# A change to a kernel

A Trainium2 kernel in Tile for eight cores. Each change is traced through the code before it is run; then its result is given, and at the end why.

## The inputs

From the reference program:

~~~python
D_MODEL = 1024
BATCH = 1
SEQ = 4096
DEPTH = 1
CHUNK = 64
Q_BLOCK = 128
FOX_HEADS = 8
FOX_HEAD_DIM = 64
FOX_WIDTH = FOX_HEADS * FOX_HEAD_DIM
RET_HEADS = 4
RET_HEAD_DIM = 128
RET_WIDTH = RET_HEADS * RET_HEAD_DIM
D_MIX = FOX_WIDTH + RET_WIDTH
SPLIT_SIZES = [FOX_WIDTH, FOX_WIDTH, FOX_WIDTH, FOX_WIDTH, FOX_HEADS, RET_WIDTH, RET_WIDTH, RET_WIDTH, RET_WIDTH]
D_IN = sum(SPLIT_SIZES)
ROPE_BASE = 10000.0
NORM_EPS = 1e-6
GN_EPS = 1e-5
kernel_name = "hybrid_fox_retention_block"
_drawn_inputs = setup_float32
def setup_float32(seed: int = 0) -> dict:
    key = jax.random.key(0)
    kx, kg1, kin, kfb, kout, kg2 = jax.random.split(key, 6)
    x = jax.random.normal(kx, (BATCH, SEQ, D_MODEL), jnp.float32)
    pre_norm_gain = 1.0 + 0.02 * jax.random.normal(kg1, (DEPTH, D_MODEL), jnp.float32)
    w_in = jax.random.normal(kin, (DEPTH, D_MODEL, D_IN), jnp.float32) * (D_MODEL ** -0.5)
    fox_forget_bias = jnp.linspace(1.0, 6.0, FOX_HEADS, dtype=jnp.float32)[None, :] + 0.01 * jax.random.normal(kfb, (DEPTH, FOX_HEADS), jnp.float32)
    w_out = jax.random.normal(kout, (DEPTH, D_MIX, D_MODEL), jnp.float32) * (D_MIX ** -0.5)
    post_norm_gain = 1.0 + 0.02 * jax.random.normal(kg2, (DEPTH, D_MODEL), jnp.float32)
    return {"x": x, "pre_norm_gain": pre_norm_gain, "w_in": w_in, "fox_forget_bias": fox_forget_bias, "w_out": w_out, "post_norm_gain": post_norm_gain}
def setup_float32(seed=0):
    import zlib
    import numpy as np
    out = dict(_drawn_inputs(seed))
    spreads = {}
    factors = {}
    for name, (base, spread) in spreads.items():
        noise = np.random.default_rng([zlib.crc32(name.encode()), seed]).standard_normal(out[name].shape)
        drawn = base * np.exp(spread * noise) if base else spread * noise
        out[name] = __import__('jax').numpy.asarray(drawn.astype(out[name].dtype))
    for name, factor in factors.items():
        out[name] = (out[name] * factor).astype(out[name].dtype)
    return out
def setup_inputs():
    return {k: jnp.asarray(v).astype(jnp.bfloat16) for k, v in setup_float32(0).items()}
~~~

## The kernel

This version passes the check below.

~~~python
import numpy as np
import ml_dtypes
import concourse.bass as bass
import concourse.tile as tile
from concourse import mybir
from concourse.kernels.custom_comms.mesh import (
    tile_mesh_allgather_device,
    tile_mesh_alltoall_device,
)
BF = mybir.dt.bfloat16
F32 = mybir.dt.float32
ACT = mybir.ActivationFunctionType
ALU = mybir.AluOpType
AX = mybir.AxisListType
GROUPS = [list(range(8))]
NP_BF = ml_dtypes.bfloat16
AXES = ("core_a", "core_b", "hbm")
VW = 70
def input_shard_spec():
    return {"x": (None, AXES, None)}
def _tables():
    lg = np.log1p(-np.exp(np.linspace(np.log(1.0 / 32), np.log(1.0 / 512), 4)))
    inv = 1.0 / (10000.0 ** (np.arange(64) / 64.0))
    ang = np.arange(4096)[:, None] * inv[None, :]
    cos, sin = np.cos(ang), np.sin(ang)
    rope = np.stack([cos, -sin, sin], 1).reshape(8, 4, 128, 3, 64).transpose(0, 2, 1, 3, 4)
    rope = np.ascontiguousarray(rope.reshape(8, 128, 768)).astype(NP_BF)
    i = np.arange(128)
    sc = 128.0 ** -0.5
    dec = np.zeros((128, 4, 4, 128))
    for h in range(4):
        for d in range(4):
            m = np.exp(lg[h] * np.abs(128 * d + i[None, :] - i[:, None]))
            if d == 0:
                m = m * ((i[:, None] // 64) <= (i[None, :] // 64))
            dec[:, h, d, :] = m * sc
    dec = dec.reshape(128, 2048).astype(NP_BF)
    loc = np.arange(512)
    qdec = np.exp(lg[:, None] * (loc[None, :] + 1.0))
    qdec = np.broadcast_to(qdec.reshape(1, 2048), (128, 2048)).astype(NP_BF)
    kdec = np.exp(lg[None, None, :] * (511.0 - (np.arange(4)[None, :, None] * 128 + i[:, None, None]))) * sc
    kdec = kdec.reshape(128, 16).astype(np.float32)
    wst = np.zeros((8, 8, 4))
    for r in range(8):
        for s in range(r):
            wst[r, s] = np.exp(lg * 512.0 * (r - 1 - s))
    wst = np.broadcast_to(wst.reshape(8, 1, 32), (8, 128, 32)).astype(np.float32)
    tri = (i[:, None] <= i[None, :]).astype(NP_BF)
    ident = np.eye(128).astype(NP_BF)
    neg = np.where(i[:, None] > i[None, :], -1e30, 0.0).astype(NP_BF)
    ones = np.ones((128, 128)).astype(NP_BF)
    blk = np.zeros((128, 2))
    blk[:64, 0] = 1
    blk[64:, 1] = 1
    cst = np.concatenate([tri, ident, neg, ones, blk.astype(NP_BF)], axis=1)
    return rope, dec, np.ascontiguousarray(qdec), kdec, np.ascontiguousarray(wst), cst
def kernel(tc, ins, outs):
    nc = tc.nc
    out = outs[0]
    rope_np, dec_np, qdec_np, kdec_np, wst_np, cst_np = _tables()
    rope_d = nc.inline_tensor(rope_np, name="ropetab")
    dec_d = nc.inline_tensor(dec_np, name="dectab")
    qdec_d = nc.inline_tensor(qdec_np, name="qdectab")
    kdec_d = nc.inline_tensor(kdec_np, name="kdectab")
    wst_d = nc.inline_tensor(wst_np, name="wsttab")
    cst_d = nc.inline_tensor(cst_np, name="csttab")
    x = ins["x"][0]
    w_in = ins["w_in"][0].rearrange("(k p) c -> p k c", p=128)
    w_out = ins["w_out"][0].rearrange("(k p) c -> p k c", p=128)
    pid = nc.sync.partition_id()
    from contextlib import ExitStack
    with ExitStack() as es:
        cp = es.enter_context(tc.sbuf_pool(name="const", bufs=1))
        wk = es.enter_context(tc.sbuf_pool(name="work", bufs=2))
        pp = es.enter_context(tc.sbuf_pool(name="pt", bufs=3))
        ps_s = es.enter_context(tc.psum_pool(name="ps_s", bufs=2))
        ps_a = es.enter_context(tc.psum_pool(name="ps_a", bufs=1))
        ps_g = es.enter_context(tc.psum_pool(name="ps_g", bufs=2))
        def T(name, shape, dt=BF, tag="", bufs=None):
            return cp.tile(shape, dt, name=name, tag=tag or name, bufs=bufs)
        xin = T("xin", [128, 4, 1024])
        for t in range(4):
            (nc.sync if t % 2 == 0 else nc.scalar).dma_start(out=xin[:, t, :], in_=x[t * 128:(t + 1) * 128, :])
        g1b = T("g1b", [128, 1024])
        nc.gpsimd.dma_start(out=g1b[:], in_=ins["pre_norm_gain"][0:1, :].partition_broadcast(128) if False else ins["pre_norm_gain"][0:1, :].broadcast_to([128, 1024]))
        cst = T("cst", [128, 514])
        nc.gpsimd.dma_start(out=cst[:], in_=cst_d[:, :])
        tri, ident, neg, ones, blk = cst[:, 0:128], cst[:, 128:256], cst[:, 256:384], cst[:, 384:512], cst[:, 512:514]
        def wload(name, c0, n, eng):
            t = T(name, [128, 8, n], tag="w" if n == 512 else "", bufs=4 if n == 512 else None)
            eng.dma_start(out=t[:], in_=w_in[:, :, c0:c0 + n])
            return t
        wfk = wload("wfk", 512, 512, nc.sync)
        wfq = wload("wfq", 0, 512, nc.sync)
        wfv = wload("wfv", 1024, 512, nc.sync)
        wff = wload("wff", 2048, 8, nc.gpsimd)
        fbb = T("fbb", [128, 8])
        nc.gpsimd.dma_start(out=fbb[:], in_=ins["fox_forget_bias"][0:1, :].broadcast_to([128, 8]))
        wrk = wload("wrk", 2568, 512, nc.sync)
        wrv = wload("wrv", 3080, 512, nc.sync)
        wrq = wload("wrq", 2056, 512, nc.sync)
        wfz = wload("wfz", 1536, 512, nc.sync)
        wrz = wload("wrz", 3592, 512, nc.sync)
        rope = T("rope", [128, 4, 3, 64])
        nc.sync.dma_start(out=rope[:], in_=rope_d[bass.ds(pid, 1)].rearrange("o p (t c d) -> p (o t) c d", t=4, c=3))
        wst = T("wst", [128, 8, 4], F32)
        nc.sync.dma_start(out=wst[:], in_=wst_d[bass.ds(pid, 1)].rearrange("o p (r h) -> p (o r) h", r=8))
        dec = T("dec", [128, 4, 512])
        nc.sync.dma_start(out=dec[:], in_=dec_d[:, :].rearrange("p (h c) -> p h c", h=4))
        qdec = T("qdec", [128, 4, 512])
        nc.sync.dma_start(out=qdec[:], in_=qdec_d[:, :].rearrange("p (h c) -> p h c", h=4))
        kdec = T("kdec", [128, 4, 4], F32)
        nc.sync.dma_start(out=kdec[:], in_=kdec_d[:, :].rearrange("p (t h) -> p t h", t=4))
        wo = T("wo", [128, 8, 1024])
        nc.sync.dma_start(out=wo[:], in_=w_out)
        g2b = T("g2b", [128, 1024])
        nc.sync.dma_start(out=g2b[:], in_=ins["post_norm_gain"][0:1, :].broadcast_to([128, 1024]))
        mhalf = T("mhalf", [128, 16], F32)
        nc.vector.memset(mhalf[:], -0.5)
        def rsqrt(o, i, n):
            nc.gpsimd.tensor_tensor(out=o, in0=i, in1=mhalf[:, 0:n], op=ALU.pow)
        xT = T("xT", [128, 8, 512])
        for t in range(4):
            sq = wk.tile([128, 1024], BF, name="sq", bufs=1)
            ssq = wk.tile([128, 1], F32, name="ssq")
            nc.scalar.activation(sq[:], xin[:, t, :], ACT.Square, accum_out=ssq[:])
            ms = wk.tile([128, 1], F32, name="ms")
            nc.vector.tensor_scalar(ms[:], ssq[:], 1.0 / 1024, 1e-6, op0=ALU.mult, op1=ALU.add)
            rstd = wk.tile([128, 1], F32, name="rstd")
            rsqrt(rstd[:], ms[:], 1)
            xs = wk.tile([128, 1024], BF, name="xs")
            nc.vector.scalar_tensor_tensor(out=xs[:], in0=xin[:, t, :], scalar=rstd[:], in1=g1b[:], op0=ALU.mult, op1=ALU.mult)
            pt = ps_g.tile([128, 8, 128], BF, name="g")
            for k in range(8):
                nc.tensor.transpose(pt[:, k, :], xs[:, k * 128:(k + 1) * 128], ident)
            if t % 2 == 0:
                nc.scalar.copy(out=xT[:, :, t * 128:(t + 1) * 128], in_=pt[:])
            else:
                nc.vector.tensor_copy(out=xT[:, :, t * 128:(t + 1) * 128], in_=pt[:])
        qk_send = T("qk_send", [64, 2, 8, 512], tag="big")
        QT = T("QT", [66, 8, 512])
        KT = T("KT", [66, 8, 512])
        nc.vector.memset(KT[64:66, :, :], 1.0)
        qs_prod = T("prod", [128, 3, 4, 512], tag="p12")
        for which, w in ((1, wfk), (0, wfq)):
            for m in range(4):
                p = ps_g.tile([128, 512], F32, name="g")
                for k in range(8):
                    nc.tensor.matmul(p[:], lhsT=w[:, k, m * 128:(m + 1) * 128], rhs=xT[:, k, :], start=(k == 0), stop=(k == 7))
                sc = 1.0 if which else 0.125
                nc.scalar.activation(qk_send[:, which, 2 * m, :], p[0:64, :], ACT.Copy, scale=sc)
                nc.vector.tensor_scalar(qk_send[:, which, 2 * m + 1, :], p[64:128, :], sc, None, op0=ALU.mult)
            tile_mesh_alltoall_device(tc, (KT if which else QT)[0:64], qk_send[:, which], replica_groups=GROUPS)
        for m in range(4):
            for e in range(2):
                h = 2 * m + e
                for kind, (a, b) in enumerate(((0, 1), (0, 0), (1, 1))):
                    nc.vector.tensor_tensor(out=qs_prod[64 * e:64 * e + 64, kind, m, :], in0=qk_send[:, a, h, :], in1=qk_send[:, b, h, :], op=ALU.mult)
        v_send = T("v_send", [128, 8, 4, VW], tag="vsz")
        nc.vector.memset(v_send[:, :, :, 64:65], 1.0)
        pf = ps_a.tile([128, 4, 8], F32, name="acc0")
        nc.vector.memset(pf[:], 0.0)
        for t in range(4):
            for k in range(8):
                nc.tensor.matmul(pf[:, t, :], lhsT=xT[:, k, t * 128:(t + 1) * 128], rhs=wff[:, k, :], start=False, stop=(k == 7), skip_group_check=True)
        for t in range(4):
            p = ps_g.tile([128, 512], F32, name="g")
            for k in range(8):
                nc.tensor.matmul(p[:], lhsT=xT[:, k, t * 128:(t + 1) * 128], rhs=wfv[:, k, :], start=(k == 0), stop=(k == 7))
            nc.scalar.copy(out=v_send[:, :, t, 0:64], in_=p[:].rearrange("p (h d) -> p h d", h=8))
        fl = T("fl", [128, 4, 8], F32)
        nc.vector.tensor_tensor(out=fl[:], in0=pf[:], in1=fbb[:].unsqueeze(1).broadcast_to([128, 4, 8]), op=ALU.add)
        fa = T("fa", [128, 32], F32)
        flf = fl[:].rearrange("p t h -> p (t h)")
        nc.scalar.activation(fa[:], flf, ACT.Abs)
        fe = T("fe", [128, 32], F32)
        nc.scalar.activation(fe[:], fa[:], ACT.Exp, scale=-1.0)
        fln = T("fln", [128, 32], F32)
        nc.scalar.activation(fln[:], fe[:], ACT.Ln, bias=1.0)
        logf = T("logf", [128, 4, 8], F32)
        nc.vector.scalar_tensor_tensor(out=logf[:].rearrange("p t h -> p (t h)"), in0=flf, scalar=0.0, in1=fln[:], op0=ALU.min, op1=ALU.subtract)
        lf_th = logf[:].rearrange("p t h -> p h t")
        nc.vector.tensor_copy(out=v_send[:, :, :, 68], in_=lf_th)
        nc.vector.tensor_tensor(out=v_send[:, :, :, 69], in0=lf_th, in1=v_send[:, :, :, 68], op=ALU.subtract)
        pn = ps_a.tile([128, 3, 4, 8], F32, name="acc1")
        for kind in range(3):
            for t in range(4):
                for m in range(4):
                    nc.tensor.matmul(pn[:, kind, t, 2 * m:2 * m + 2], lhsT=qs_prod[:, kind, m, t * 128:(t + 1) * 128], rhs=blk, start=True, stop=True, skip_group_check=True)
        for kind in range(3):
            nc.vector.tensor_copy(out=v_send[:, :, :, 65 + kind], in_=pn[:, kind].rearrange("p t h -> p h t"))
        Vr = T("Vr", [128, 32, VW])
        tile_mesh_alltoall_device(tc, Vr[:].rearrange("p (r t) c -> p r (t c)", r=8), v_send[:].rearrange("p r t c -> p r (t c)"), replica_groups=GROUPS)
        pc = ps_g.tile([128, 2, 32], F32, name="g")
        nc.vector.memset(pc[:], 0.0)
        for a, m in ((0, tri), (1, ones)):
            for c in (68, 69):
                nc.tensor.matmul(pc[:, a, :], lhsT=m, rhs=Vr[:, :, c], start=False, stop=(c == 69), skip_group_check=True)
        cc = T("cc", [128, 2, 32], F32)
        nc.vector.tensor_copy(out=cc[:], in_=pc[:])
        one32 = T("one32", [128, 32], F32)
        nc.vector.memset(one32[:], 1.0)
        incl = T("incl", [128, 32], F32)
        nc.vector.tensor_tensor_scan(out=incl[:], data0=one32[:], data1=cc[:, 1, :], initial=0.0, op0=ALU.mult, op1=ALU.add)
        cg = T("cg", [128, 32], F32)
        nc.vector.tensor_tensor(out=cg[:], in0=incl[:], in1=cc[:, 1, :], op=ALU.subtract)
        nc.vector.tensor_tensor(out=cg[:], in0=cg[:], in1=cc[:, 0, :], op=ALU.add)
        negc = T("negc", [128, 32], F32)
        nc.vector.tensor_scalar(negc[:], cg[:], -1.0, None, op0=ALU.mult)
        rr = T("rr", [128, 32], F32)
        nc.vector.tensor_tensor(out=rr[:], in0=cg[:], in1=Vr[:, :, 65], op=ALU.subtract)
        hl = T("hl", [128, 2, 32])
        nc.vector.tensor_copy(out=hl[:, 0, :], in_=rr[:])
        nc.vector.tensor_tensor(out=hl[:, 1, :], in0=rr[:], in1=hl[:, 0, :], op=ALU.subtract)
        pr = ps_g.tile([64, 128], BF, name="g")
        nc.tensor.transpose(pr[:], hl[:].rearrange("p a j -> p (a j)"), ident)
        rows = T("rows", [64, 128])
        nc.vector.tensor_copy(out=rows[:], in_=pr[:])
        for a in range(2):
            (nc.sync if a == 0 else nc.scalar).dma_start(
                out=QT[64 + a:65 + a].rearrange("o r (t i) -> o (r t) i", t=4),
                in_=rows[32 * a:32 * a + 32, :])
        o_recvs = []
        for b in range(4):
            acc0 = ps_a.tile([128, 4, 65], F32, name="acc0")
            acc1 = ps_a.tile([128, 4, 65], F32, name="acc1")
            nc.vector.memset(acc0[:], 0.0)
            nc.vector.memset(acc1[:], 0.0)
            accs = (acc0, acc1)
            for rj in range(8):
                for tj in range(4):
                    j = 4 * rj + tj
                    rm = rj if tj <= b else rj + 1
                    if rm > 7:
                        continue
                    st = ps_s.tile([128, 2, 512], F32, name="st")
                    lhs = KT[:, rj, tj * 128:(tj + 1) * 128]
                    for hf in range(2):
                        r0, r1 = max(rm, 4 * hf), 4 * hf + 4
                        if r0 >= r1:
                            continue
                        diag = tj == b and r0 <= rj < r1
                        nc.tensor.matmul(st[:, hf, (r0 - 4 * hf) * 128:512], lhsT=lhs, rhs=QT[:, r0:r1, b * 128:(b + 1) * 128], start=True, stop=not diag, skip_group_check=True)
                        if diag:
                            nc.tensor.matmul(st[:, hf, (rj - 4 * hf) * 128:(rj - 4 * hf + 1) * 128], lhsT=ident, rhs=neg, start=False, stop=True, skip_group_check=True)
                    P = pp.tile([128, 1024], BF, name="P")
                    nc.scalar.activation(P[:, rm * 128:1024], st[:].rearrange("p a c -> p (a c)")[:, rm * 128:1024], ACT.Exp, bias=negc[:, j:j + 1])
                    for r in range(rm, 8):
                        nc.tensor.matmul(accs[r // 4][:, r % 4, :], lhsT=P[:, r * 128:(r + 1) * 128], rhs=Vr[:, j, 0:65], start=False, stop=(j == 4 * r + b), skip_group_check=True)
            o_send = wk.tile([128, 8, 64], BF, name="o_send")
            for hf in range(2):
                rec = wk.tile([128, 4], F32, name="rec")
                nc.vector.reciprocal(rec[:], accs[hf][:, :, 64])
                nc.vector.tensor_tensor(out=o_send[:, 4 * hf:4 * hf + 4, :], in0=accs[hf][:, :, 0:64], in1=rec[:].unsqueeze(2).broadcast_to([128, 4, 64]), op=ALU.mult)
            o_recv = T(f"o_recv{b}", [128, 8, 64])
            tile_mesh_alltoall_device(tc, o_recv[:], o_send[:], replica_groups=GROUPS)
            o_recvs.append(o_recv)
        def proj_nat(w, t):
            p = ps_g.tile([128, 512], F32, name="g")
            for k in range(8):
                nc.tensor.matmul(p[:], lhsT=xT[:, k, t * 128:(t + 1) * 128], rhs=w[:, k, :], start=(k == 0), stop=(k == 7))
            return p
        def gate(w, name):
            g = T(name, [128, 4, 512], tag="kdz" if name == "szr" else "vsz")
            for t in range(4):
                p = proj_nat(w, t)
                th = wk.tile([128, 512], BF, name="th")
                nc.scalar.activation(th[:], p[:], ACT.Tanh, scale=0.5)
                nc.vector.scalar_tensor_tensor(out=g[:, t, :], in0=th[:], scalar=1.0, in1=p[:], op0=ALU.add, op1=ALU.mult)
            return g
        qT = T("qT", [128, 4, 512])
        kT = T("kT", [128, 4, 512])
        kd = T("kd", [128, 4, 512], tag="kdz")
        rv = T("rv", [128, 4, 512])
        for which, w in ((1, wrk), (0, wrq)):
            for t in range(4):
                p = proj_nat(w, t)
                p4 = p[:].rearrange("p (h c d) -> p h c d", h=4, c=2)
                a = wk.tile([128, 4, 2, 64], BF, name="rota")
                bb = wk.tile([128, 4, 2, 64], BF, name="rotb")
                for c in range(2):
                    nc.vector.tensor_tensor(out=a[:, :, c, :], in0=p4[:, :, c, :], in1=rope[:, t, 0:1, :].broadcast_to([128, 4, 64]), op=ALU.mult)
                    nc.vector.tensor_tensor(out=bb[:, :, c, :], in0=p4[:, :, 1 - c, :], in1=rope[:, t, 1 + c:2 + c, :].broadcast_to([128, 4, 64]), op=ALU.mult)
                rot = wk.tile([128, 512], BF, name="rot")
                nc.vector.tensor_tensor(out=rot[:], in0=a[:].rearrange("p h c d -> p (h c d)"), in1=bb[:].rearrange("p h c d -> p (h c d)"), op=ALU.add)
                if which:
                    nc.vector.tensor_tensor(out=kd[:, t, :].rearrange("p (h d) -> p h d", h=4), in0=rot[:].rearrange("p (h d) -> p h d", h=4), in1=kdec[:, t, :].unsqueeze(2).broadcast_to([128, 4, 128]), op=ALU.mult)
                pt = ps_g.tile([128, 4, 128], BF, name="g")
                for h in range(4):
                    nc.tensor.transpose(pt[:, h, :], rot[:, h * 128:(h + 1) * 128], ident)
                nc.vector.tensor_copy(out=(kT if which else qT)[:, :, t * 128:(t + 1) * 128], in_=pt[:])
            if which:
                for t in range(4):
                    p = proj_nat(wrv, t)
                    nc.vector.tensor_copy(out=rv[:, t, :], in_=p[:])
                pe = ps_g.tile([128, 4, 128], F32, name="g")
                nc.vector.memset(pe[:], 0.0)
                for t in range(4):
                    for h in range(4):
                        nc.tensor.matmul(pe[:, h, :], lhsT=kd[:, t, h * 128:(h + 1) * 128], rhs=rv[:, t, h * 128:(h + 1) * 128], start=False, stop=(t == 3), skip_group_check=True)
                e_send = T("e_send", [128, 512])
                nc.vector.tensor_copy(out=e_send[:], in_=pe[:].rearrange("p h d -> p (h d)"))
                e_all = T("e_all", [128, 8, 512], tag="w", bufs=4)
                tile_mesh_allgather_device(tc, e_all[:], e_send[:], "R p f -> S p R f", replica_groups=GROUPS)
        qg = T("qg", [128, 4, 512])
        nc.vector.tensor_tensor(out=qg[:], in0=qT[:], in1=qdec[:], op=ALU.mult)
        ew = e_all
        nc.vector.tensor_tensor(out=ew[:].rearrange("p r (h d) -> p (r h) d", h=4), in0=e_all[:].rearrange("p r (h d) -> p (r h) d", h=4), in1=wst[:].rearrange("p r h -> p (r h)").unsqueeze(2).broadcast_to([128, 32, 128]), op=ALU.mult)
        for n in (4, 2, 1):
            nc.vector.tensor_tensor(out=ew[:, 0:n, :], in0=ew[:, 0:n, :], in1=ew[:, n:2 * n, :], op=ALU.add)
        scd = T("scd", [128, 4, 1280], tag="p12")
        soff = (0, 512, 896, 1152)
        for h in range(4):
            for a in range(4):
                n = (4 - a) * 128
                p = ps_g.tile([128, 512], F32, name="g")
                nc.tensor.matmul(p[:, 0:n], lhsT=kT[:, h, a * 128:(a + 1) * 128], rhs=qT[:, h, a * 128:512], start=True, stop=True)
                nc.vector.tensor_tensor(out=scd[:, h, soff[a]:soff[a] + n], in0=p[:, 0:n], in1=dec[:, h, 0:n], op=ALU.mult)
        szr = gate(wrz, "szr")
        szf = gate(wfz, "szf")
        mixT = T("mixT", [128, 8, 512], tag="w", bufs=4)
        for t in range(4):
            p = ps_g.tile([128, 4, 128], F32, name="g")
            nc.vector.memset(p[:], 0.0)
            for h in range(4):
                for a in range(t + 1):
                    nc.tensor.matmul(p[:, h, :], lhsT=scd[:, h, soff[a] + (t - a) * 128:soff[a] + (t - a + 1) * 128], rhs=rv[:, a, h * 128:(h + 1) * 128], start=False, stop=False, skip_group_check=True)
                nc.tensor.matmul(p[:, h, :], lhsT=qg[:, h, t * 128:(t + 1) * 128], rhs=ew[:, 0, h * 128:(h + 1) * 128], start=False, stop=True, skip_group_check=True)
            oret = wk.tile([128, 4, 128], F32, name="oret")
            nc.vector.tensor_copy(out=oret[:], in_=p[:])
            st6 = wk.tile([128, 4, 6], F32, name="st6")
            mv = wk.tile([128, 4, 2], F32, name="mv")
            for h in range(4):
                nc.vector.bn_stats(st6[:, h, :], oret[:, h, :])
                nc.vector.bn_aggr(mv[:, h, :], st6[:, h, :])
            ve = wk.tile([128, 4], F32, name="ve")
            nc.vector.tensor_scalar(ve[:], mv[:, :, 1], 1.0, 1e-5, op0=ALU.mult, op1=ALU.add)
            rs = wk.tile([128, 4], F32, name="rs")
            rsqrt(rs[:], ve[:], 4)
            on = wk.tile([128, 512], BF, name="on")
            for h in range(4):
                nc.vector.tensor_scalar(on[:, h * 128:(h + 1) * 128], oret[:, h, :], mv[:, h, 0:1], rs[:, h:h + 1], op0=ALU.subtract, op1=ALU.mult)
            mr = wk.tile([128, 512], BF, name="mr")
            nc.vector.scalar_tensor_tensor(out=mr[:], in0=on[:], scalar=0.5, in1=szr[:, t, :], op0=ALU.mult, op1=ALU.mult)
            pt = ps_g.tile([128, 4, 128], BF, name="g")
            for h in range(4):
                nc.tensor.transpose(pt[:, h, :], mr[:, h * 128:(h + 1) * 128], ident)
            nc.vector.tensor_copy(out=mixT[:, 4:8, t * 128:(t + 1) * 128], in_=pt[:])
        for t in range(4):
            mf = wk.tile([128, 512], BF, name="mr")
            nc.vector.scalar_tensor_tensor(out=mf[:], in0=o_recvs[t][:].rearrange("p h d -> p (h d)"), scalar=0.5, in1=szf[:, t, :], op0=ALU.mult, op1=ALU.mult)
            pt = ps_g.tile([128, 4, 128], BF, name="g")
            for h in range(4):
                nc.tensor.transpose(pt[:, h, :], mf[:, h * 128:(h + 1) * 128], ident)
            nc.vector.tensor_copy(out=mixT[:, 0:4, t * 128:(t + 1) * 128], in_=pt[:])
            ph = []
            ss2 = wk.tile([128, 2], F32, name="ss2")
            for n in range(2):
                p = ps_g.tile([128, 512], F32, name="g")
                for e in (4, 5, 6, 7, 0, 1, 2, 3):
                    nc.tensor.matmul(p[:], lhsT=mixT[:, e, t * 128:(t + 1) * 128], rhs=wo[:, e, n * 512:(n + 1) * 512], start=(e == 4), stop=(e == 3))
                sq = wk.tile([128, 512], BF, name="sq", bufs=1)
                nc.scalar.activation(sq[:], p[:], ACT.Square, accum_out=ss2[:, n:n + 1])
                ph.append(p)
            ms = wk.tile([128, 1], F32, name="ms")
            nc.vector.tensor_tensor(out=ms[:], in0=ss2[:, 0:1], in1=ss2[:, 1:2], op=ALU.add)
            nc.vector.tensor_scalar(ms[:], ms[:], 1.0 / 1024, 1e-6, op0=ALU.mult, op1=ALU.add)
            rstd = wk.tile([128, 1], F32, name="rstd")
            rsqrt(rstd[:], ms[:], 1)
            y = wk.tile([128, 1024], BF, name="y")
            for n in range(2):
                yt = wk.tile([128, 512], F32, name="yt", bufs=1)
                s = slice(n * 512, (n + 1) * 512)
                nc.vector.scalar_tensor_tensor(out=yt[:], in0=ph[n][:], scalar=rstd[:], in1=g2b[:, s], op0=ALU.mult, op1=ALU.mult)
                nc.vector.tensor_tensor(out=y[:, s], in0=yt[:], in1=xin[:, t, s], op=ALU.add)
            y_all = T("y_all", [128, 8, 1024], tag="big")
            tile_mesh_allgather_device(tc, y_all[:], y[:], "R p f -> S p R f", replica_groups=GROUPS)
            ov = out[0].rearrange("(r t p) d -> t p r d", r=8, t=4)
            nc.sync.dma_start(out=ov[t], in_=y_all[:])
~~~

## The check

Each version is built for the chip and then run in the instruction-level simulator with its race detector on. The run must end, and the outputs must be finite and agree with the reference within bounds. A version can fail by a data race, a semaphore race, a deadlock, NaN or inf, wrong values, a read of memory that it has not written, or a refusal by the build. The simulator fills memory that was never written with NaN and refuses most reads of bytes that still belong to an earlier tile. Tile gives a tile its slot at its first write; tiles of one tag take their slots in the order in which the code first writes them, while other ready work may be reordered; a deadlock over slots is found when the kernel is built. The race detector takes semaphore waits and drains, with what follows from them, as order. Queue order serves between TensorE's matmuls and transposes, except in the row-tile case below; on another engine it does not order a compute instruction's write after an earlier compute instruction's read, whatever the distance. It also counts as data races, when nothing orders them, two engines on one PSUM bank and 32-partition quadrant, reads included; two matmuls from different row tiles of one tiling mode into one bank and quadrant; and two Pool instructions in which different Q7 cores both read or both write the same 16 partitions, the cores being counted from each operand's start partition. A wait on an engine's compute instruction covers its earlier compute instructions. Most reads of SBUF or PSUM bytes last written under another tensor's name are refused, padding included.

## Change 1, to the kernel above

~~~diff
--- before.py
+++ after.py
@@ -15,7 +15,7 @@
 GROUPS = [list(range(8))]
 NP_BF = ml_dtypes.bfloat16
 AXES = ("core_a", "core_b", "hbm")
-VW = 70
+VW = 68
 def input_shard_spec():
     return {"x": (None, AXES, None)}
 def _tables():
@@ -82,35 +82,35 @@
         for t in range(4):
             (nc.sync if t % 2 == 0 else nc.scalar).dma_start(out=xin[:, t, :], in_=x[t * 128:(t + 1) * 128, :])
         g1b = T("g1b", [128, 1024])
-        nc.gpsimd.dma_start(out=g1b[:], in_=ins["pre_norm_gain"][0:1, :].partition_broadcast(128) if False else ins["pre_norm_gain"][0:1, :].broadcast_to([128, 1024]))
+        nc.sync.dma_start(out=g1b[:], in_=ins["pre_norm_gain"][0:1, :].broadcast_to([128, 1024]))
         cst = T("cst", [128, 514])
-        nc.gpsimd.dma_start(out=cst[:], in_=cst_d[:, :])
-        tri, ident, neg, ones, blk = cst[:, 0:128], cst[:, 128:256], cst[:, 256:384], cst[:, 384:512], cst[:, 512:514]
+        nc.scalar.dma_start(out=cst[:], in_=cst_d[:, :])
+        tri, ident, neg, ones = cst[:, 0:128], cst[:, 128:256], cst[:, 256:384], cst[:, 384:512]
         def wload(name, c0, n, eng):
             t = T(name, [128, 8, n], tag="w" if n == 512 else "", bufs=4 if n == 512 else None)
             eng.dma_start(out=t[:], in_=w_in[:, :, c0:c0 + n])
             return t
-        wfk = wload("wfk", 512, 512, nc.sync)
-        wfq = wload("wfq", 0, 512, nc.sync)
         wfv = wload("wfv", 1024, 512, nc.sync)
         wff = wload("wff", 2048, 8, nc.gpsimd)
         fbb = T("fbb", [128, 8])
         nc.gpsimd.dma_start(out=fbb[:], in_=ins["fox_forget_bias"][0:1, :].broadcast_to([128, 8]))
+        wfk = wload("wfk", 512, 512, nc.sync)
+        wfq = wload("wfq", 0, 512, nc.sync)
         wrk = wload("wrk", 2568, 512, nc.sync)
+        rope = T("rope", [128, 4, 3, 64])
+        nc.sync.dma_start(out=rope[:], in_=rope_d[bass.ds(pid, 1)].rearrange("o p (t c d) -> p (o t) c d", t=4, c=3))
+        kdec = T("kdec", [128, 4, 4], F32)
+        nc.sync.dma_start(out=kdec[:], in_=kdec_d[:, :].rearrange("p (t h) -> p t h", t=4))
+        wst = T("wst", [128, 8, 4], F32)
+        nc.sync.dma_start(out=wst[:], in_=wst_d[bass.ds(pid, 1)].rearrange("o p (r h) -> p (o r) h", r=8))
         wrv = wload("wrv", 3080, 512, nc.sync)
         wrq = wload("wrq", 2056, 512, nc.sync)
-        wfz = wload("wfz", 1536, 512, nc.sync)
-        wrz = wload("wrz", 3592, 512, nc.sync)
-        rope = T("rope", [128, 4, 3, 64])
-        nc.sync.dma_start(out=rope[:], in_=rope_d[bass.ds(pid, 1)].rearrange("o p (t c d) -> p (o t) c d", t=4, c=3))
-        wst = T("wst", [128, 8, 4], F32)
-        nc.sync.dma_start(out=wst[:], in_=wst_d[bass.ds(pid, 1)].rearrange("o p (r h) -> p (o r) h", r=8))
         dec = T("dec", [128, 4, 512])
         nc.sync.dma_start(out=dec[:], in_=dec_d[:, :].rearrange("p (h c) -> p h c", h=4))
         qdec = T("qdec", [128, 4, 512])
         nc.sync.dma_start(out=qdec[:], in_=qdec_d[:, :].rearrange("p (h c) -> p h c", h=4))
-        kdec = T("kdec", [128, 4, 4], F32)
-        nc.sync.dma_start(out=kdec[:], in_=kdec_d[:, :].rearrange("p (t h) -> p t h", t=4))
+        wfz = wload("wfz", 1536, 512, nc.sync)
+        wrz = wload("wrz", 3592, 512, nc.sync)
         wo = T("wo", [128, 8, 1024])
         nc.sync.dma_start(out=wo[:], in_=w_out)
         g2b = T("g2b", [128, 1024])
@@ -121,9 +121,13 @@
             nc.gpsimd.tensor_tensor(out=o, in0=i, in1=mhalf[:, 0:n], op=ALU.pow)
         xT = T("xT", [128, 8, 512])
         for t in range(4):
-            sq = wk.tile([128, 1024], BF, name="sq", bufs=1)
             ssq = wk.tile([128, 1], F32, name="ssq")
-            nc.scalar.activation(sq[:], xin[:, t, :], ACT.Square, accum_out=ssq[:])
+            if t % 2 == 0:
+                sq = wk.tile([128, 1024], BF, name="sq", bufs=1)
+                nc.scalar.activation(sq[:], xin[:, t, :], ACT.Square, accum_out=ssq[:])
+            else:
+                sqv = wk.tile([128, 1024], BF, name="y")
+                nc.vector.scalar_tensor_tensor(out=sqv[:], in0=xin[:, t, :], scalar=1.0, in1=xin[:, t, :], op0=ALU.mult, op1=ALU.mult, accum_out=ssq[:])
             ms = wk.tile([128, 1], F32, name="ms")
             nc.vector.tensor_scalar(ms[:], ssq[:], 1.0 / 1024, 1e-6, op0=ALU.mult, op1=ALU.add)
             rstd = wk.tile([128, 1], F32, name="rstd")
@@ -133,41 +137,27 @@
             pt = ps_g.tile([128, 8, 128], BF, name="g")
             for k in range(8):
                 nc.tensor.transpose(pt[:, k, :], xs[:, k * 128:(k + 1) * 128], ident)
-            if t % 2 == 0:
+            if t < 3:
                 nc.scalar.copy(out=xT[:, :, t * 128:(t + 1) * 128], in_=pt[:])
             else:
                 nc.vector.tensor_copy(out=xT[:, :, t * 128:(t + 1) * 128], in_=pt[:])
-        qk_send = T("qk_send", [64, 2, 8, 512], tag="big")
         QT = T("QT", [66, 8, 512])
         KT = T("KT", [66, 8, 512])
-        nc.vector.memset(KT[64:66, :, :], 1.0)
-        qs_prod = T("prod", [128, 3, 4, 512], tag="p12")
-        for which, w in ((1, wfk), (0, wfq)):
-            for m in range(4):
-                p = ps_g.tile([128, 512], F32, name="g")
-                for k in range(8):
-                    nc.tensor.matmul(p[:], lhsT=w[:, k, m * 128:(m + 1) * 128], rhs=xT[:, k, :], start=(k == 0), stop=(k == 7))
-                sc = 1.0 if which else 0.125
-                nc.scalar.activation(qk_send[:, which, 2 * m, :], p[0:64, :], ACT.Copy, scale=sc)
-                nc.vector.tensor_scalar(qk_send[:, which, 2 * m + 1, :], p[64:128, :], sc, None, op0=ALU.mult)
-            tile_mesh_alltoall_device(tc, (KT if which else QT)[0:64], qk_send[:, which], replica_groups=GROUPS)
-        for m in range(4):
-            for e in range(2):
-                h = 2 * m + e
-                for kind, (a, b) in enumerate(((0, 1), (0, 0), (1, 1))):
-                    nc.vector.tensor_tensor(out=qs_prod[64 * e:64 * e + 64, kind, m, :], in0=qk_send[:, a, h, :], in1=qk_send[:, b, h, :], op=ALU.mult)
+        nc.gpsimd.memset(KT[64:66, :, :], 1.0)
+        def proj_nat(w, t):
+            p = ps_g.tile([128, 512], F32, name="g")
+            for k in range(8):
+                nc.tensor.matmul(p[:], lhsT=xT[:, k, t * 128:(t + 1) * 128], rhs=w[:, k, :], start=(k == 0), stop=(k == 7))
+            return p
         v_send = T("v_send", [128, 8, 4, VW], tag="vsz")
-        nc.vector.memset(v_send[:, :, :, 64:65], 1.0)
+        nc.gpsimd.memset(v_send[:, :, :, 64:65], 1.0)
         pf = ps_a.tile([128, 4, 8], F32, name="acc0")
         nc.vector.memset(pf[:], 0.0)
         for t in range(4):
             for k in range(8):
                 nc.tensor.matmul(pf[:, t, :], lhsT=xT[:, k, t * 128:(t + 1) * 128], rhs=wff[:, k, :], start=False, stop=(k == 7), skip_group_check=True)
-        for t in range(4):
-            p = ps_g.tile([128, 512], F32, name="g")
-            for k in range(8):
-                nc.tensor.matmul(p[:], lhsT=xT[:, k, t * 128:(t + 1) * 128], rhs=wfv[:, k, :], start=(k == 0), stop=(k == 7))
-            nc.scalar.copy(out=v_send[:, :, t, 0:64], in_=p[:].rearrange("p (h d) -> p h d", h=8))
+            p = proj_nat(wfv, t)
+            nc.vector.tensor_copy(out=v_send[:, :, t, 0:64], in_=p[:].rearrange("p (h d) -> p h d", h=8))
         fl = T("fl", [128, 4, 8], F32)
         nc.vector.tensor_tensor(out=fl[:], in0=pf[:], in1=fbb[:].unsqueeze(1).broadcast_to([128, 4, 8]), op=ALU.add)
         fa = T("fa", [128, 32], F32)
@@ -180,22 +170,61 @@
         logf = T("logf", [128, 4, 8], F32)
         nc.vector.scalar_tensor_tensor(out=logf[:].rearrange("p t h -> p (t h)"), in0=flf, scalar=0.0, in1=fln[:], op0=ALU.min, op1=ALU.subtract)
         lf_th = logf[:].rearrange("p t h -> p h t")
-        nc.vector.tensor_copy(out=v_send[:, :, :, 68], in_=lf_th)
-        nc.vector.tensor_tensor(out=v_send[:, :, :, 69], in0=lf_th, in1=v_send[:, :, :, 68], op=ALU.subtract)
-        pn = ps_a.tile([128, 3, 4, 8], F32, name="acc1")
-        for kind in range(3):
-            for t in range(4):
-                for m in range(4):
-                    nc.tensor.matmul(pn[:, kind, t, 2 * m:2 * m + 2], lhsT=qs_prod[:, kind, m, t * 128:(t + 1) * 128], rhs=blk, start=True, stop=True, skip_group_check=True)
-        for kind in range(3):
-            nc.vector.tensor_copy(out=v_send[:, :, :, 65 + kind], in_=pn[:, kind].rearrange("p t h -> p h t"))
+        nc.vector.tensor_copy(out=v_send[:, :, :, 65], in_=lf_th)
+        nc.vector.tensor_tensor(out=v_send[:, :, :, 66], in0=lf_th, in1=v_send[:, :, :, 65], op=ALU.subtract)
         Vr = T("Vr", [128, 32, VW])
         tile_mesh_alltoall_device(tc, Vr[:].rearrange("p (r t) c -> p r (t c)", r=8), v_send[:].rearrange("p r t c -> p r (t c)"), replica_groups=GROUPS)
+        qk_send = T("qk_send", [64, 2, 8, 512], tag="big")
+        for which, w in ((1, wfk), (0, wfq)):
+            for m in range(4):
+                p = ps_g.tile([128, 512], F32, name="g")
+                for k in range(8):
+                    nc.tensor.matmul(p[:], lhsT=w[:, k, m * 128:(m + 1) * 128], rhs=xT[:, k, :], start=(k == 0), stop=(k == 7))
+                sc = 1.0 if which else 0.125
+                nc.scalar.activation(qk_send[:, which, 2 * m, :], p[0:64, :], ACT.Copy, scale=sc)
+                nc.vector.tensor_scalar(qk_send[:, which, 2 * m + 1, :], p[64:128, :], sc, None, op0=ALU.mult)
+            tile_mesh_alltoall_device(tc, (KT if which else QT)[0:64], qk_send[:, which], replica_groups=GROUPS)
+        qT = T("qT", [128, 4, 512])
+        kT = T("kT", [128, 4, 512])
+        kd = T("kd", [128, 4, 512], tag="kdz")
+        rv = T("rv", [128, 4, 512])
+        def ret_qk(which, w, t):
+            p = proj_nat(w, t)
+            p4 = p[:].rearrange("p (h c d) -> p h c d", h=4, c=2)
+            a = wk.tile([128, 4, 2, 64], BF, name="rota")
+            bb = wk.tile([128, 4, 2, 64], BF, name="rotb")
+            for c in range(2):
+                nc.vector.tensor_tensor(out=a[:, :, c, :], in0=p4[:, :, c, :], in1=rope[:, t, 0:1, :].broadcast_to([128, 4, 64]), op=ALU.mult)
+                nc.vector.tensor_tensor(out=bb[:, :, c, :], in0=p4[:, :, 1 - c, :], in1=rope[:, t, 1 + c:2 + c, :].broadcast_to([128, 4, 64]), op=ALU.mult)
+            rot = wk.tile([128, 512], BF, name="rot")
+            nc.vector.tensor_tensor(out=rot[:], in0=a[:].rearrange("p h c d -> p (h c d)"), in1=bb[:].rearrange("p h c d -> p (h c d)"), op=ALU.add)
+            if which:
+                nc.vector.tensor_tensor(out=kd[:, t, :].rearrange("p (h d) -> p h d", h=4), in0=rot[:].rearrange("p (h d) -> p h d", h=4), in1=kdec[:, t, :].unsqueeze(2).broadcast_to([128, 4, 128]), op=ALU.mult)
+            return rot
+        def ret_tr(which, t, rot):
+            pt = ps_g.tile([128, 4, 128], BF, name="g")
+            for h in range(4):
+                nc.tensor.transpose(pt[:, h, :], rot[:, h * 128:(h + 1) * 128], ident)
+            nc.vector.tensor_copy(out=(kT if which else qT)[:, :, t * 128:(t + 1) * 128], in_=pt[:])
+        e_all = T("e_all", [128, 8, 512], tag="w", bufs=4)
+        for t in range(4):
+            rot = ret_qk(1, wrk, t)
+            p = proj_nat(wrv, t)
+            nc.scalar.copy(out=rv[:, t, :], in_=p[:])
+            ret_tr(1, t, rot)
+        pe = ps_a.tile([128, 4, 128], F32, name="acc1")
+        nc.vector.memset(pe[:], 0.0)
+        for t in range(4):
+            for h in range(4):
+                nc.tensor.matmul(pe[:, h, :], lhsT=kd[:, t, h * 128:(h + 1) * 128], rhs=rv[:, t, h * 128:(h + 1) * 128], start=False, stop=(t == 3), skip_group_check=True)
+        e_send = T("e_send", [128, 512])
+        nc.vector.tensor_copy(out=e_send[:], in_=pe[:].rearrange("p h d -> p (h d)"))
+        tile_mesh_allgather_device(tc, e_all[:], e_send[:], "R p f -> S p R f", replica_groups=GROUPS)
         pc = ps_g.tile([128, 2, 32], F32, name="g")
         nc.vector.memset(pc[:], 0.0)
         for a, m in ((0, tri), (1, ones)):
-            for c in (68, 69):
-                nc.tensor.matmul(pc[:, a, :], lhsT=m, rhs=Vr[:, :, c], start=False, stop=(c == 69), skip_group_check=True)
+            for c in (65, 66):
+                nc.tensor.matmul(pc[:, a, :], lhsT=m, rhs=Vr[:, :, c], start=False, stop=(c == 66), skip_group_check=True)
         cc = T("cc", [128, 2, 32], F32)
         nc.vector.tensor_copy(out=cc[:], in_=pc[:])
         one32 = T("one32", [128, 32], F32)
@@ -207,8 +236,14 @@
         nc.vector.tensor_tensor(out=cg[:], in0=cg[:], in1=cc[:, 0, :], op=ALU.add)
         negc = T("negc", [128, 32], F32)
         nc.vector.tensor_scalar(negc[:], cg[:], -1.0, None, op0=ALU.mult)
+        pn = ps_g.tile([128, 32], F32, name="g")
+        for r in range(0, 8, 2):
+            prod = wk.tile([64, 2, 512], BF, name="xs")
+            nc.vector.tensor_tensor(out=prod[:], in0=QT[0:64, r:r + 2, :], in1=KT[0:64, r:r + 2, :], op=ALU.mult)
+            for i in range(8):
+                nc.tensor.matmul(pn[:, 4 * r + i:4 * r + i + 1], lhsT=prod[:, i // 4, (i % 4) * 128:(i % 4 + 1) * 128], rhs=ones[0:64, 0:1], start=True, stop=True, skip_group_check=True)
         rr = T("rr", [128, 32], F32)
-        nc.vector.tensor_tensor(out=rr[:], in0=cg[:], in1=Vr[:, :, 65], op=ALU.subtract)
+        nc.vector.tensor_tensor(out=rr[:], in0=cg[:], in1=pn[:], op=ALU.subtract)
         hl = T("hl", [128, 2, 32])
         nc.vector.tensor_copy(out=hl[:, 0, :], in_=rr[:])
         nc.vector.tensor_tensor(out=hl[:, 1, :], in0=rr[:], in1=hl[:, 0, :], op=ALU.subtract)
@@ -220,33 +255,39 @@
             (nc.sync if a == 0 else nc.scalar).dma_start(
                 out=QT[64 + a:65 + a].rearrange("o r (t i) -> o (r t) i", t=4),
                 in_=rows[32 * a:32 * a + 32, :])
-        o_recvs = []
-        for b in range(4):
+        o_recvs = [None] * 4
+        def attention(b):
             acc0 = ps_a.tile([128, 4, 65], F32, name="acc0")
             acc1 = ps_a.tile([128, 4, 65], F32, name="acc1")
             nc.vector.memset(acc0[:], 0.0)
             nc.vector.memset(acc1[:], 0.0)
             accs = (acc0, acc1)
-            for rj in range(8):
-                for tj in range(4):
-                    j = 4 * rj + tj
-                    rm = rj if tj <= b else rj + 1
-                    if rm > 7:
+            late = None
+            def av(j, rm, P):
+                for r in range(rm, 8):
+                    nc.tensor.matmul(accs[r // 4][:, r % 4, :], lhsT=P[:, r * 128:(r + 1) * 128], rhs=Vr[:, j, 0:65], start=False, stop=(j == 4 * r + b), skip_group_check=True)
+            for j in range(32):
+                rj, tj = divmod(j, 4)
+                rm = rj if tj <= b else rj + 1
+                if rm > 7:
+                    continue
+                st = ps_s.tile([128, 2, 512], F32, name="st")
+                lhs = KT[:, rj, tj * 128:(tj + 1) * 128]
+                for hf in range(2):
+                    r0, r1 = max(rm, 4 * hf), 4 * hf + 4
+                    if r0 >= r1:
                         continue
-                    st = ps_s.tile([128, 2, 512], F32, name="st")
-                    lhs = KT[:, rj, tj * 128:(tj + 1) * 128]
-                    for hf in range(2):
-                        r0, r1 = max(rm, 4 * hf), 4 * hf + 4
-                        if r0 >= r1:
-                            continue
-                        diag = tj == b and r0 <= rj < r1
-                        nc.tensor.matmul(st[:, hf, (r0 - 4 * hf) * 128:512], lhsT=lhs, rhs=QT[:, r0:r1, b * 128:(b + 1) * 128], start=True, stop=not diag, skip_group_check=True)
-                        if diag:
-                            nc.tensor.matmul(st[:, hf, (rj - 4 * hf) * 128:(rj - 4 * hf + 1) * 128], lhsT=ident, rhs=neg, start=False, stop=True, skip_group_check=True)
-                    P = pp.tile([128, 1024], BF, name="P")
-                    nc.scalar.activation(P[:, rm * 128:1024], st[:].rearrange("p a c -> p (a c)")[:, rm * 128:1024], ACT.Exp, bias=negc[:, j:j + 1])
-                    for r in range(rm, 8):
-                        nc.tensor.matmul(accs[r // 4][:, r % 4, :], lhsT=P[:, r * 128:(r + 1) * 128], rhs=Vr[:, j, 0:65], start=False, stop=(j == 4 * r + b), skip_group_check=True)
+                    diag = tj == b and r0 <= rj < r1
+                    nc.tensor.matmul(st[:, hf, (r0 - 4 * hf) * 128:512], lhsT=lhs, rhs=QT[:, r0:r1, b * 128:(b + 1) * 128], start=True, stop=not diag, skip_group_check=True)
+                    if diag:
+                        nc.tensor.matmul(st[:, hf, (rj - 4 * hf) * 128:(rj - 4 * hf + 1) * 128], lhsT=ident, rhs=neg, start=False, stop=True, skip_group_check=True)
+                P = pp.tile([128, 1024], BF, name="P")
+                nc.scalar.activation(P[:, rm * 128:1024], st[:].rearrange("p a c -> p (a c)")[:, rm * 128:1024], ACT.Exp, bias=negc[:, j:j + 1])
+                if late:
+                    av(*late)
+                late = (j, rm, P)
+                yield (8 - rm) * (66 + 36)
+            av(*late)
             o_send = wk.tile([128, 8, 64], BF, name="o_send")
             for hf in range(2):
                 rec = wk.tile([128, 4], F32, name="rec")
@@ -254,72 +295,25 @@
                 nc.vector.tensor_tensor(out=o_send[:, 4 * hf:4 * hf + 4, :], in0=accs[hf][:, :, 0:64], in1=rec[:].unsqueeze(2).broadcast_to([128, 4, 64]), op=ALU.mult)
             o_recv = T(f"o_recv{b}", [128, 8, 64])
             tile_mesh_alltoall_device(tc, o_recv[:], o_send[:], replica_groups=GROUPS)
-            o_recvs.append(o_recv)
-        def proj_nat(w, t):
-            p = ps_g.tile([128, 512], F32, name="g")
-            for k in range(8):
-                nc.tensor.matmul(p[:], lhsT=xT[:, k, t * 128:(t + 1) * 128], rhs=w[:, k, :], start=(k == 0), stop=(k == 7))
-            return p
-        def gate(w, name):
-            g = T(name, [128, 4, 512], tag="kdz" if name == "szr" else "vsz")
-            for t in range(4):
-                p = proj_nat(w, t)
-                th = wk.tile([128, 512], BF, name="th")
-                nc.scalar.activation(th[:], p[:], ACT.Tanh, scale=0.5)
-                nc.vector.scalar_tensor_tensor(out=g[:, t, :], in0=th[:], scalar=1.0, in1=p[:], op0=ALU.add, op1=ALU.mult)
-            return g
-        qT = T("qT", [128, 4, 512])
-        kT = T("kT", [128, 4, 512])
-        kd = T("kd", [128, 4, 512], tag="kdz")
-        rv = T("rv", [128, 4, 512])
-        for which, w in ((1, wrk), (0, wrq)):
-            for t in range(4):
-                p = proj_nat(w, t)
-                p4 = p[:].rearrange("p (h c d) -> p h c d", h=4, c=2)
-                a = wk.tile([128, 4, 2, 64], BF, name="rota")
-                bb = wk.tile([128, 4, 2, 64], BF, name="rotb")
-                for c in range(2):
-                    nc.vector.tensor_tensor(out=a[:, :, c, :], in0=p4[:, :, c, :], in1=rope[:, t, 0:1, :].broadcast_to([128, 4, 64]), op=ALU.mult)
-                    nc.vector.tensor_tensor(out=bb[:, :, c, :], in0=p4[:, :, 1 - c, :], in1=rope[:, t, 1 + c:2 + c, :].broadcast_to([128, 4, 64]), op=ALU.mult)
-                rot = wk.tile([128, 512], BF, name="rot")
-                nc.vector.tensor_tensor(out=rot[:], in0=a[:].rearrange("p h c d -> p (h c d)"), in1=bb[:].rearrange("p h c d -> p (h c d)"), op=ALU.add)
-                if which:
-                    nc.vector.tensor_tensor(out=kd[:, t, :].rearrange("p (h d) -> p h d", h=4), in0=rot[:].rearrange("p (h d) -> p h d", h=4), in1=kdec[:, t, :].unsqueeze(2).broadcast_to([128, 4, 128]), op=ALU.mult)
-                pt = ps_g.tile([128, 4, 128], BF, name="g")
-                for h in range(4):
-                    nc.tensor.transpose(pt[:, h, :], rot[:, h * 128:(h + 1) * 128], ident)
-                nc.vector.tensor_copy(out=(kT if which else qT)[:, :, t * 128:(t + 1) * 128], in_=pt[:])
-            if which:
-                for t in range(4):
-                    p = proj_nat(wrv, t)
-                    nc.vector.tensor_copy(out=rv[:, t, :], in_=p[:])
-                pe = ps_g.tile([128, 4, 128], F32, name="g")
-                nc.vector.memset(pe[:], 0.0)
-                for t in range(4):
-                    for h in range(4):
-                        nc.tensor.matmul(pe[:, h, :], lhsT=kd[:, t, h * 128:(h + 1) * 128], rhs=rv[:, t, h * 128:(h + 1) * 128], start=False, stop=(t == 3), skip_group_check=True)
-                e_send = T("e_send", [128, 512])
-                nc.vector.tensor_copy(out=e_send[:], in_=pe[:].rearrange("p h d -> p (h d)"))
-                e_all = T("e_all", [128, 8, 512], tag="w", bufs=4)
-                tile_mesh_allgather_device(tc, e_all[:], e_send[:], "R p f -> S p R f", replica_groups=GROUPS)
-        qg = T("qg", [128, 4, 512])
-        nc.vector.tensor_tensor(out=qg[:], in0=qT[:], in1=qdec[:], op=ALU.mult)
-        ew = e_all
-        nc.vector.tensor_tensor(out=ew[:].rearrange("p r (h d) -> p (r h) d", h=4), in0=e_all[:].rearrange("p r (h d) -> p (r h) d", h=4), in1=wst[:].rearrange("p r h -> p (r h)").unsqueeze(2).broadcast_to([128, 32, 128]), op=ALU.mult)
-        for n in (4, 2, 1):
-            nc.vector.tensor_tensor(out=ew[:, 0:n, :], in0=ew[:, 0:n, :], in1=ew[:, n:2 * n, :], op=ALU.add)
+            o_recvs[b] = o_recv
+        szr = T("szr", [128, 4, 512], tag="kdz")
+        szf = T("szf", [128, 4, 512], tag="vsz")
+        mixT = T("mixT", [128, 8, 512], tag="w", bufs=4)
         scd = T("scd", [128, 4, 1280], tag="p12")
         soff = (0, 512, 896, 1152)
-        for h in range(4):
-            for a in range(4):
-                n = (4 - a) * 128
-                p = ps_g.tile([128, 512], F32, name="g")
-                nc.tensor.matmul(p[:, 0:n], lhsT=kT[:, h, a * 128:(a + 1) * 128], rhs=qT[:, h, a * 128:512], start=True, stop=True)
-                nc.vector.tensor_tensor(out=scd[:, h, soff[a]:soff[a] + n], in0=p[:, 0:n], in1=dec[:, h, 0:n], op=ALU.mult)
-        szr = gate(wrz, "szr")
-        szf = gate(wfz, "szf")
-        mixT = T("mixT", [128, 8, 512], tag="w", bufs=4)
-        for t in range(4):
+        qg = T("qg", [128, 4, 512])
+        ew = e_all
+        def gate(w, g, t):
+            p = proj_nat(w, t)
+            th = wk.tile([128, 512], BF, name="th")
+            nc.scalar.activation(th[:], p[:], ACT.Tanh, scale=0.5)
+            nc.vector.scalar_tensor_tensor(out=g[:, t, :], in0=th[:], scalar=1.0, in1=p[:], op0=ALU.add, op1=ALU.mult)
+        def to_mixT(src, e0, t):
+            pt = ps_g.tile([128, 4, 128], BF, name="g")
+            for h in range(4):
+                nc.tensor.transpose(pt[:, h, :], src[:, h * 128:(h + 1) * 128], ident)
+            nc.vector.tensor_copy(out=mixT[:, e0:e0 + 4, t * 128:(t + 1) * 128], in_=pt[:])
+        def ret_out(t):
             p = ps_g.tile([128, 4, 128], F32, name="g")
             nc.vector.memset(p[:], 0.0)
             for h in range(4):
@@ -342,17 +336,11 @@
                 nc.vector.tensor_scalar(on[:, h * 128:(h + 1) * 128], oret[:, h, :], mv[:, h, 0:1], rs[:, h:h + 1], op0=ALU.subtract, op1=ALU.mult)
             mr = wk.tile([128, 512], BF, name="mr")
             nc.vector.scalar_tensor_tensor(out=mr[:], in0=on[:], scalar=0.5, in1=szr[:, t, :], op0=ALU.mult, op1=ALU.mult)
-            pt = ps_g.tile([128, 4, 128], BF, name="g")
-            for h in range(4):
-                nc.tensor.transpose(pt[:, h, :], mr[:, h * 128:(h + 1) * 128], ident)
-            nc.vector.tensor_copy(out=mixT[:, 4:8, t * 128:(t + 1) * 128], in_=pt[:])
-        for t in range(4):
+            return mr
+        def out_tile(t):
             mf = wk.tile([128, 512], BF, name="mr")
             nc.vector.scalar_tensor_tensor(out=mf[:], in0=o_recvs[t][:].rearrange("p h d -> p (h d)"), scalar=0.5, in1=szf[:, t, :], op0=ALU.mult, op1=ALU.mult)
-            pt = ps_g.tile([128, 4, 128], BF, name="g")
-            for h in range(4):
-                nc.tensor.transpose(pt[:, h, :], mf[:, h * 128:(h + 1) * 128], ident)
-            nc.vector.tensor_copy(out=mixT[:, 0:4, t * 128:(t + 1) * 128], in_=pt[:])
+            to_mixT(mf, 0, t)
             ph = []
             ss2 = wk.tile([128, 2], F32, name="ss2")
             for n in range(2):
@@ -377,3 +365,49 @@
             tile_mesh_allgather_device(tc, y_all[:], y[:], "R p f -> S p R f", replica_groups=GROUPS)
             ov = out[0].rearrange("(r t p) d -> t p r d", r=8, t=4)
             nc.sync.dma_start(out=ov[t], in_=y_all[:])
+        def fillers():
+            for t in range(4):
+                rot = ret_qk(0, wrq, t)
+                yield 2100
+                ret_tr(0, t, rot)
+                yield 260
+            nc.vector.tensor_tensor(out=qg[:], in0=qT[:], in1=qdec[:], op=ALU.mult)
+            for h in range(4):
+                for a in range(4):
+                    n = (4 - a) * 128
+                    p = ps_g.tile([128, 512], F32, name="g")
+                    nc.tensor.matmul(p[:, 0:n], lhsT=kT[:, h, a * 128:(a + 1) * 128], rhs=qT[:, h, a * 128:512], start=True, stop=True)
+                    nc.vector.tensor_tensor(out=scd[:, h, soff[a]:soff[a] + n], in0=p[:, 0:n], in1=dec[:, h, 0:n], op=ALU.mult)
+                    yield n / 1.95
+            nc.vector.tensor_tensor(out=ew[:].rearrange("p r (h d) -> p (r h) d", h=4), in0=e_all[:].rearrange("p r (h d) -> p (r h) d", h=4), in1=wst[:].rearrange("p r h -> p (r h)").unsqueeze(2).broadcast_to([128, 32, 128]), op=ALU.mult)
+            for n in (4, 2, 1):
+                nc.vector.tensor_tensor(out=ew[:, 0:n, :], in0=ew[:, 0:n, :], in1=ew[:, n:2 * n, :], op=ALU.add)
+            for t in range(4):
+                gate(wrz, szr, t)
+                yield 2100
+                mr = ret_out(t)
+                yield (t + 2) * 280
+                gate(wfz, szf, t)
+                yield 2100
+                to_mixT(mr, 4, t)
+                yield 260
+        fl_it = fillers()
+        budget = 0.0
+        cnt = 0
+        for b in range(4):
+            for c in attention(b):
+                cnt += 1
+                if b > 0 and cnt == 29 + 29 // 2 + 30 * (b - 1):
+                    out_tile(b - 1)
+                    budget -= 4500
+                budget += c * 0.85
+                while budget > 0 and fl_it is not None:
+                    d = next(fl_it, None)
+                    if d is None:
+                        fl_it = None
+                        break
+                    budget -= d
+        if fl_it is not None:
+            for _ in fl_it:
+                pass
+        out_tile(3)
~~~

### Trace

Step 1. Hunks in order.
- VW 70→68: v_send and Vr row width.
- g1b and cst move from the gpsimd queue to sync and scalar. `blk` is gone. Loads are reordered in tag "w" (4 slots).
- Norm: odd t squares on VectorE into `sqv`, name "y". The xT copy engine changes.
- The qs_prod block is gone. The KT[64:66] and v_send[..., 64:65] memsets move from VectorE to Pool. proj_nat moves up and is interleaved with pf.
- v_send columns become 65 and 66. The old pn is removed, and qk_send moves after Vr.
- Retention k/v moves ahead of attention, and pe uses ps_a "acc1". pc reads columns 65 and 66.
- The new pn sits in ps_g "g", with prod in wk "xs".
- Attention becomes a generator whose P is used one trip late. Gates, scd and ret_out become fillers driven by a budget.

Step 2. Tag "w". The write order is wfv, wfk, wfq, wrk, wrv, wrq, wfz, wrz, e_all, mixT. wrv takes wfv's slot, wrq wfk's, wfz wfq's and wrz wrk's. Does e_all close a cycle? `tile_mesh_allgather_device(tc, e_all[:]` comes after the last `proj_nat(wrv, t)`, so wrv's slot is free without any later instruction. mixT is first written after `ret_qk(0, wrq, t)` has run for t=3, which frees wrq. No cycle appears.

Step 3. Could out_tile read mixT or szf too early? A unit of attention pays 102*0.85 = 86.7. Block 0 has 29 trips: sum(8-rj)=36 plus 3*28=84, so 120 units. out_tile(0) comes at cnt 43, before that trip's payment. The 13 earlier trips of b=1 give 30+26+22+5=83. Supply is 203*86.7 = 17600. Before `to_mixT(mr, 4, 0)` the fillers cost 9440 + 2625.6 + 2100 + 560 + 2100 = 16825.6, so it has been traced, with about 775 to spare.

At cnt 73 the supply is (120+128+86)*86.7-4500 = 24458 against 22125.6. At cnt 103 it is 468*86.7-9000 = 31576 against 27705.6. Each count falls inside its block (30..59, 60..90, 91..122), and `o_recvs[b] = o_recv` was set when the previous block ended. out_tile(3) follows the exhausted generator. The order holds.

Step 4. PSUM. ps_s takes 4 banks, acc0 and acc1 two, "g" two: 8 in all. pe is 512 fp32, one bank, zeroed by memset and never started, so either bit state adds to or overwrites zero. pn uses start=True on single-shot columns. The Trainium skill's PSUM page says such a start clears bits, not data, so earlier columns survive. All pn matmuls have K=64 at partition 0, one row tile. Holding pn blocks one "g" slot, and no other "g" tile is taken before rr reads it. In out_tile two "g" slots are held by ph and released by the yt instructions, with no third request between. P has 3 buffers and two live at most. "mr" has two: one ret_out result held across a yield, plus mf. These waits all end.

Step 5. Values. The new pn column is 4r+i for token tile i%4 of... r and r+1: with i=0..7 the columns run 4r..4r+7, and `prod[:, i // 4, ...]` picks r or r+1. This matches j=4*rj+tj. rr subtracts the q·k diagonal, as before. Operands QT[0:64], KT[0:64] and prod all start in quadrant 0. The late av keeps j order, and `av(*late)` flushes the last. The accumulation of `accum_out` with op1 mult is taken as a sum; its builder is not printed.

Step 6. v_send columns at VW=68. Writers: 0:64 by the tensor_copy, 64 by the Pool memset, 65 by lf_th, 66 by the residual. Column 67 has no writer. `v_send[:].rearrange("p r t c -> p r (t c)")` sends all 68. Is that read harmless? v_send is the first tile of "vsz", so the bytes hold the NaN fill and no older tile's data. Readers of Vr take 0:65, 65 and 66 only, so no value depends on it. Yet the check lists a read of memory never written as a failure, and the exchange's DMA performs one. This stays open as a fault; whether a pure copy of such bytes is refused is not printed.

Step 7. Pool neighbours. The new lines are `nc.gpsimd.memset(KT[64:66, :, :], 1.0)` and, next on Pool in code, `nc.gpsimd.memset(v_send[:, :, :, 64:65], 1.0)`. Cores are counted from each operand's start partition. For KT the start is 64, so core 0 writes partitions 64 and 65. For v_send the start is 0, so core 4 writes partitions 64 to 79. Different cores thus write the same 16 partitions. Does a wait separate them? The tiles are different, neither instruction reads anything, and no tracked dependency joins them. The Trainium skill's GPSIMD page says consecutive Pool instructions are not a barrier between Q7 cores and that completion gates only what waits on the semaphore.

Step 8. Do the bytes have to coincide? The stated rule counts two reads as well, which a byte conflict would not; it names partitions, like the PSUM bank rule. The same question meets the Pool `pow` of rsqrt: its core 4 writes rstd at 64 to 79 shortly before KT's core 0. The t=3 rstd feeds VectorE, not KT, so no wait follows from it either. In the earlier version the KT memset was on VectorE, and every Pool compute operand started at 0 and spanned 128 partitions, so core k always met its own partitions. The change introduces the mismatch. Whether the builder adds an ordering here is not printed.

Step 9. Remaining places. The first szr write waits for kd's last read by pe; szf waits for v_send's exchange; y_all waits for qk_send's. In `fillers`, the ew multiply is in place and follows the gather. `ones[0:64, 0:1]` is loaded with cst. No further fault shows.

Step 10. Weighing. Two suspicions remain. The Pool pair of step 7 comes earlier in the program and lacks an order on every schedule the printed lines show. The unwritten column 67 of step 6 is met later, at the v exchange, and touches no value used. The forecast is a data race between the KT memset and its Pool neighbours, with the unwritten read as the next candidate.

Verdict before the run: it fails with a data race (chance of passing: 27 in 100).

### Result

The version read memory that it had not written, or went out of bounds.

~~~text
concourse.bass_interp.WorkerFailure: Worker process crashed during simulation: 5 (exit code 1)
Worker 5 raised RuntimeError: Attempt to read data for sbuf tensor v_send_239 (id: 50) accessed memory that's partially uninitialized
~~~

## Trying a fix

Step 6 found it. Worker 5 reports `v_send_239`, id 50, as partially uninitialized: with `VW = 68` columns 0:64, 64, 65 and 66 have writers and 67 has none, yet the exchange sends all 68. The repair can write column 67 first; widening the existing memset adds no instruction.

~~~diff
--- before.py
+++ after.py
@@ -151,5 +151,5 @@
             return p
         v_send = T("v_send", [128, 8, 4, VW], tag="vsz")
-        nc.gpsimd.memset(v_send[:, :, :, 64:65], 1.0)
+        nc.gpsimd.memset(v_send[:, :, :, 64:VW], 1.0)
         pf = ps_a.tile([128, 4, 8], F32, name="acc0")
         nc.vector.memset(pf[:], 0.0)
~~~

The memset now covers columns 64 to 67; 65 and 66 are overwritten on VectorE, which Tile orders after it as a tracked write after write, and column 67 is never used. No tile grows. The Pool pair of steps 7 and 8 remains: the KT memset starts at partition 64 and its neighbours at 0. The crash may have hidden a race there, unless the builder orders the pair, so a pass is only somewhat likely. Chance of passing: 56 in 100.

The patched version passed the check.

The run confirms that giving column 67 a writer removes the refusal; the patched version was not run on a chip. The patch cures the fault by initializing the padding and keeps `VW = 68`. Where the Pool pair is a hazard, the KT memset is the place to mend; the pass proves nothing about it on a chip.

## Why change 1 failed

The deciding rule comes from the stated check: a read of memory that the version has not written is a failure, and the exchange reads whole rows, used or not.

The earlier kernel, with `VW = 70`, sent whole rows too. What protected it was `v_send[:, :, :, 65 + kind]` for three kinds, filling 65 to 67, with the logs at 68 and 69.

On a chip, column 67 would carry stale bytes that no result uses (not run).

The trace in hindsight. Step 6 found the fault and its lines, yet left it open because "whether a pure copy of such bytes is refused is not printed". The check prints it: "a read of memory that it has not written". Unused padding is no exception.

Step 10 then ranked the Pool pair of steps 7 and 8 above it, as lacking order "on every schedule the printed lines show". That was not established. Step 8 applied the check's rule as printed, which counts the same partitions whatever the bytes, but it closed on "Whether the builder adds an ordering here is not printed". The patched version still has `nc.gpsimd.memset(KT[64:66, :, :], 1.0)` beside the widened memset, and it passed with the race detector on. Why is not shown, and that pass settles nothing about the chip, where the hazard of two cores on the same 16 partitions is real. The skill page's measured case is a read of what another core wrote, and neither memset reads.

Step 3's budget sums recount correctly.

To carry over. When a change shrinks or renumbers the columns of a buffer that is sent whole, list a writer for every column up to the new width. A column that nobody uses afterwards still counts as read by the send.
